# Long depthwise convolution on VectorE rewritten as a two-phase fast FIR, with the work interleaved in it re-placed

A Trainium2 kernel in raw Bass, reviewed for correctness before it was run.

## The reference

~~~python
import jax, jax.numpy as jnp
from jax import lax
import numpy as np
D_MODEL = 1024
BATCH = 1
SEQ = 2048
DEPTH = 1
D_LRU = D_MODEL // 2
D_CM = D_MODEL - D_LRU
D_MIX = D_LRU + D_CM
LRU_HEADS = 8
LRU_HEAD_DIM = D_LRU // LRU_HEADS
CM_GROUPS = 8
CONV_SHORT = 4
CONV_LONG = 31
LRU_C = 8.0
D_FF = ((8 * D_MODEL + 3 * 256 - 1) // (3 * 256)) * 256
D_IN = 2 * D_LRU + 2 * D_CM
EPS = 1e-6
kernel_name = "hymba_style_rglru_conformer_hybrid"
def rmsnorm(x, g):
    xf = x.astype(jnp.float32)
    y = xf * lax.rsqrt(jnp.mean(xf * xf, axis=-1, keepdims=True) + EPS)
    return (y * g.astype(jnp.float32)).astype(x.dtype)
def layernorm(x, g, b):
    xf = x.astype(jnp.float32)
    mu = jnp.mean(xf, axis=-1, keepdims=True)
    var = jnp.mean(jnp.square(xf - mu), axis=-1, keepdims=True)
    y = (xf - mu) * lax.rsqrt(var + EPS)
    return (y * g.astype(jnp.float32) + b.astype(jnp.float32)).astype(x.dtype)
def causal_depthwise_conv(x, w, b):
    k = w.shape[0]
    c = x.shape[-1]
    y = lax.conv_general_dilated(
        x, w[:, None, :].astype(x.dtype), window_strides=(1,), padding=[(k - 1, 0)],
        dimension_numbers=('NWC', 'WIO', 'NWC'), feature_group_count=c)
    return y + b.astype(x.dtype)
def _lru_combine(left, right):
    a_l, b_l = left
    a_r, b_r = right
    return a_l * a_r, a_r * b_l + b_r
def rg_lru(x, w_a, b_a, w_x, b_x, lam):
    bsz, s, _ = x.shape
    xh = x.reshape(bsz, s, LRU_HEADS, LRU_HEAD_DIM)
    r = jax.nn.sigmoid(jnp.einsum('bshi,hij->bshj', xh, w_a).reshape(bsz, s, D_LRU) + b_a)
    i = jax.nn.sigmoid(jnp.einsum('bshi,hij->bshj', xh, w_x).reshape(bsz, s, D_LRU) + b_x)
    log_a = -LRU_C * r.astype(jnp.float32) * jax.nn.softplus(-lam.astype(jnp.float32))
    a = jnp.exp(log_a)
    mult = jnp.sqrt(-jnp.expm1(2.0 * log_a))
    b_in = mult * (i * x).astype(jnp.float32)
    _, h = lax.associative_scan(_lru_combine, (a, b_in), axis=1)
    return h.astype(x.dtype)
def setup_inputs(seed: int = 0) -> dict:
    key = jax.random.key(seed)
    ks = jax.random.split(key, 24)
    f32 = jnp.float32
    def nrm(k, shape, fan_in, scale=1.0):
        return jax.random.normal(k, shape, f32) * (scale * fan_in ** -0.5)
    def gain(k, shape):
        return 1.0 + 0.05 * jax.random.normal(k, shape, f32)
    def bias(k, shape):
        return 0.02 * jax.random.normal(k, shape, f32)
    u = jax.random.uniform(ks[9], (DEPTH, D_LRU), f32, 0.9, 0.999)
    a0 = u ** (1.0 / LRU_C)
    lru_lambda = jnp.log(a0) - jnp.log1p(-a0)
    return {
        "x": jax.random.normal(ks[0], (BATCH, SEQ, D_MODEL), f32),
        "norm_mix": gain(ks[1], (DEPTH, D_MODEL)),
        "w_in": nrm(ks[2], (DEPTH, D_MODEL, D_IN), D_MODEL),
        "conv4_w": nrm(ks[3], (DEPTH, CONV_SHORT, D_LRU), CONV_SHORT),
        "conv4_b": bias(ks[4], (DEPTH, D_LRU)),
        "gate_a_w": nrm(ks[5], (DEPTH, LRU_HEADS, LRU_HEAD_DIM, LRU_HEAD_DIM), LRU_HEAD_DIM),
        "gate_a_b": bias(ks[6], (DEPTH, D_LRU)),
        "gate_x_w": nrm(ks[7], (DEPTH, LRU_HEADS, LRU_HEAD_DIM, LRU_HEAD_DIM), LRU_HEAD_DIM),
        "gate_x_b": bias(ks[8], (DEPTH, D_LRU)),
        "lru_lambda": lru_lambda,
        "dw31_w": nrm(ks[10], (DEPTH, CONV_LONG, D_CM), CONV_LONG),
        "dw31_b": bias(ks[11], (DEPTH, D_CM)),
        "cm_ln_g": gain(ks[12], (DEPTH, D_CM)),
        "cm_ln_b": bias(ks[13], (DEPTH, D_CM)),
        "out_norm_lru": gain(ks[14], (DEPTH, D_LRU)),
        "out_norm_cm": gain(ks[15], (DEPTH, D_CM)),
        "w_out": nrm(ks[16], (DEPTH, D_MIX, D_MODEL), D_MIX, 0.5),
        "norm_ffn": gain(ks[17], (DEPTH, D_MODEL)),
        "w_gate": nrm(ks[18], (DEPTH, D_MODEL, D_FF), D_MODEL),
        "w_up": nrm(ks[19], (DEPTH, D_MODEL, D_FF), D_MODEL),
        "w_down": nrm(ks[20], (DEPTH, D_FF, D_MODEL), D_FF, 0.5),
        "norm_final": gain(ks[21], (D_MODEL,)),
    }
def reference(x, norm_mix, w_in, conv4_w, conv4_b, gate_a_w, gate_a_b, gate_x_w, gate_x_b,
              lru_lambda, dw31_w, dw31_b, cm_ln_g, cm_ln_b, out_norm_lru, out_norm_cm,
              w_out, norm_ffn, w_gate, w_up, w_down, norm_final):
    for l in range(DEPTH):
        h = rmsnorm(x, norm_mix[l])
        proj = jnp.einsum('bsd,de->bse', h, w_in[l])
        x_lru = proj[..., :D_LRU]
        g_lru = proj[..., D_LRU:2 * D_LRU]
        v_cm = proj[..., 2 * D_LRU:2 * D_LRU + D_CM]
        g_cm = proj[..., 2 * D_LRU + D_CM:]
        c = causal_depthwise_conv(x_lru, conv4_w[l], conv4_b[l])
        y_lru = rg_lru(c, gate_a_w[l], gate_a_b[l], gate_x_w[l], gate_x_b[l], lru_lambda[l])
        y_lru = y_lru * jax.nn.gelu(g_lru)
        glu = v_cm * jax.nn.sigmoid(g_cm)
        d = causal_depthwise_conv(glu, dw31_w[l], dw31_b[l])
        y_cm = jax.nn.silu(layernorm(d, cm_ln_g[l], cm_ln_b[l]))
        y = jnp.concatenate([rmsnorm(y_lru, out_norm_lru[l]),
                             rmsnorm(y_cm, out_norm_cm[l])], axis=-1)
        x = x + jnp.einsum('bse,ed->bsd', y, w_out[l])
        h = rmsnorm(x, norm_ffn[l])
        f = jax.nn.silu(jnp.einsum('bsd,df->bsf', h, w_gate[l])) * jnp.einsum('bsd,df->bsf', h, w_up[l])
        x = x + jnp.einsum('bsf,fd->bsd', f, w_down[l])
    return rmsnorm(x, norm_final)
_drawn_inputs = setup_inputs
def setup_inputs(seed=0):
    import zlib
    import numpy as np
    out = dict(_drawn_inputs(seed))
    spreads = {}
    factors = {'gate_a_b': 8.0,
     'gate_x_b': 8.0,
     'dw31_b': 4.316,
     'cm_ln_g': 2.988,
     'cm_ln_b': 8.0,
     'out_norm_lru': 4.092,
     'out_norm_cm': 3.473,
     'norm_ffn': 3.088}
    for name, (base, spread) in spreads.items():
        noise = np.random.default_rng([zlib.crc32(name.encode()), seed]).standard_normal(out[name].shape)
        drawn = base * np.exp(spread * noise) if base else spread * noise
        out[name] = __import__('jax').numpy.asarray(drawn.astype(out[name].dtype))
    for name, factor in factors.items():
        out[name] = (out[name] * factor).astype(out[name].dtype)
    return out
~~~

## The kernel before

This version passed the check below.

Parts that the change does not touch are left out, as marked.

~~~python
from contextlib import ExitStack
import concourse.bass as bass
from concourse import mybir
ALU = mybir.AluOpType
ACT = mybir.ActivationFunctionType
F32 = mybir.dt.float32
F32R = mybir.dt.float32r
BF16 = mybir.dt.bfloat16
P = 128
TILE = 512
KIB = 1024
EPS = 1e-6
LRU_C = 8.0
SCRATCH = 1024
def hybrid_block(nc, x, norm_mix, w_in, conv4_w, conv4_b, gate_a_w, gate_a_b, gate_x_w, gate_x_b,
                 lru_lambda, dw31_w, dw31_b, cm_ln_g, cm_ln_b, out_norm_lru, out_norm_cm,
                 w_out, norm_ffn, w_gate, w_up, w_down, norm_final, out):
    S, D = x.shape[1], x.shape[2]
    CH = conv4_b.shape[1]
    NJ = CH // P
    KD = D // P
    KH = KD // 2
    F = w_gate.shape[2]
    TAPS4, TAPS31 = conv4_w.shape[1], dw31_w.shape[1]
    HALF = 2 * TILE
    NH = S // HALF
    NS = HALF // TILE
    NT = S // P
    TPH = HALF // P
    UNITS = NH * NJ
    PPAIRS = 2 * UNITS
    FI = F // P // 2
    WOQ = KD // 2
    HD = gate_a_w.shape[2]
# ... lines 35 to 43 left out
    R_DW, R_DWB = 0, TAPS31
    R_C4 = R_DWB + 1
    R_C4B = R_C4 + TAPS4
    R_BA, R_BX, R_LAM, R_LNG, R_LNB, R_ONL, R_ONC = range(R_C4B + 1, R_C4B + 8)
    NR = R_ONC + 1
    d_scr = nc.dram_tensor("d_scr", [NJ, P, S], F32).ap()
    y_scr = nc.dram_tensor("y_scr", [NJ, P, S], F32).ap()
    h2_scr = nc.dram_tensor("h2_scr", [NH, P, KD, HALF], F32).ap()
    hs_scr = nc.dram_tensor("hs_scr", [4, P, KD // 2, TILE], F32).ap()
    f_scr = nc.dram_tensor("f_scr", [8, FI, P, NH, TILE], F32).ap()
    x2_scr = nc.dram_tensor("x2_scr", [NT, P, D], F32).ap()
    with ExitStack() as ctx:
# ... lines 56 to 58 left out
        def sem(name):
            return ctx.enter_context(nc.semaphore(name))
# ... lines 61 to 88 left out
        junk2 = at("junk2", [P, D], BF16, 214 * KIB)
        w_hi = [at(f"w_hi{s}", [P, 2, KD, P], F32R, (64 + 16 * s) * KIB) for s in range(2)]
        w_lo = [at(f"w_lo{s}", [P, 2, KD, P], F32R, (72 + 16 * s) * KIB) for s in range(2)]
        gel = [at(f"gel{s}", [P, HALF], F32, (96 + 4 * s) * KIB) for s in range(2)]
        cv = [at(f"cv{s}", [P, HALF], F32, (104 + 4 * s) * KIB) for s in range(2)]
        c_hi = at("c_hi", [P, HALF], F32R, 112 * KIB)
        c_lo = at("c_lo", [P, HALF], F32R, 116 * KIB)
        prod = [at(f"prod{n}", [P, HALF], F32, o * KIB) for n, o in enumerate((180, 112))]
        gw_hi = at("gw_hi", [P, NJ, 2, P], F32R, 120 * KIB)
        gw_lo = at("gw_lo", [P, NJ, 2, P], F32R, 124 * KIB)
        w_raw = [at(f"w_raw{s}", [P, 2, KD, P], F32, o * KIB) for s, o in enumerate((128, 136, 200, 208))]
        h2t = [at(f"h2t{s}", [P, KD, P], F32, (136 + 4 * s) * KIB) for s in range(2)]
        uw = at("uw", [P, HALF], F32, 144 * KIB)
        su = at("su", [P, HALF], F32, 148 * KIB)
        ib = at("ib", [P, HALF], F32, 152 * KIB)
        sg = at("sg", [P, HALF], F32, 156 * KIB)
        dst = [at(f"dst{s}", [P, HALF], F32, (160 + 4 * s) * KIB) for s in range(2)]
        y_raw = [at(f"y_raw{n}", [P, KD, P], F32, o * KIB) for n, o in enumerate((90, 112, 144, 148, 156))]
        y_hi = [at(f"y_hi{n}", [P, KD, P], F32R, o * KIB) for n, o in enumerate((104, 120, 152, 160, 164))]
        y_lo = [at(f"y_lo{n}", [P, KD, P], F32R, o * KIB) for n, o in enumerate((96, 124, 156, 164, 180))]
        xt = [at(f"xt{s}", [P, D], F32, o * KIB) for s, o in enumerate((168, 172, 176, 160, 164))]
        gw_raw = at("gw_raw", [P, NJ, 2, P], F32, 180 * KIB)
        xl = at("xl", [P, HALF + 32], F32, 184 * KIB)
        glu = [at(f"glu{s}", [P, HALF + 32], F32, 184 * KIB + 4224 * (1 + s)) for s in range(2)]
        row = [at(f"row{n}", [P, D], F32, (168 + 4 * n) * KIB) for n in range(4)]
        nd = [at(f"nd{m}", [P, NJ, TILE], F32, o * KIB) for m, o in enumerate((168, 64, 144, 64))]
        nrs = [at(f"nrs{m}", [P, TILE], F32, o * KIB) for m, o in enumerate((176, 88, 94, 88))]
        ny = [at(f"ny{m}", [P, NJ, TILE], F32, o * KIB) for m, o in enumerate((200, 72, 152, 72))]
        nsq = [at(f"nsq{m}", [P, NJ, TILE], F32, o * KIB) for m, o in enumerate((208, 80, 160, 80))]
        g_row = at("g_row", [P, D], F32, 204 * KIB)
        hn = [at(f"hn{s}", [P, D], F32, (208 + 4 * s) * KIB) for s in range(2)]
        junk = at("junk", [P, D], BF16, 216 * KIB)
        o = 218 * KIB
        def small(name, n, dt=F32):
            nonlocal o
            t = at(name, [P, n], dt, o)
            o += (4 * n + 31) // 32 * 32
            return t
        ident = small("ident", P)
        mean_w = small("mean_w", P)
        par = small("par", NJ * NR)
        rate = small("rate", NJ)
        rate2 = small("rate2", NJ)
        sp = [small(f"sp{n}", NJ) for n in range(4)]
        ssq = small("ssq", NT)
        rstd = small("rstd", NT)
        rms = small("rms", 2 * NT)
        xh = small("xh", NJ * PAD4)
        gh = small("gh", NJ * PAD31)
        hl = small("hl", NJ)
        eps = small("eps", 1)
        two = small("two", 1)
        assert base + o <= nc.sbuf_usable_end, (base, o)
        par_rows = hn[0]
        DOWN_ORDER = (5, 2, 3, 4, 1, 6, 7)
        WD = {1: ((0, 0), (1, 1), ALU.add), 2: ((0, 0),), 3: ((0, 1), (1, 1), ALU.subtract),
              4: ((1, 0), (0, 0), ALU.subtract), 5: ((1, 1),), 6: ((0, 0), (0, 1), ALU.add), 7: ((1, 0), (1, 1), ALU.add)}
        PLUS, MINUS = ALU.add, ALU.subtract
        TO = {1: ((0, 0, PLUS), (1, 1, PLUS)), 2: ((1, 0, PLUS), (1, 1, MINUS)), 3: ((0, 1, PLUS), (1, 1, PLUS)),
              4: ((0, 0, PLUS), (1, 0, PLUS)), 5: ((0, 0, MINUS), (0, 1, PLUS)), 6: ((1, 1, PLUS),), 7: ((0, 0, PLUS),)}
        CHUNKS = ((0, 2), (2, 4), (4, 5), (5, 7), (7, 9), (9, 11))
        assert CHUNKS[-1][1] == FI
        SPP = len(CHUNKS)
        STEPS = [(p, k) for p in range(7) for k in range(SPP)]
        def step_chunks(j):
            return CHUNKS[STEPS[j][1]]
        def loads(j):
            return sum(1 + len(WD[DOWN_ORDER[STEPS[i][0]]][:2]) for i in range(j % 2, j + 1, 2))
        def wd_sums(j):
            return sum(len(WD[DOWN_ORDER[STEPS[i][0]]]) > 1 for i in range(j + 1))
        NB = 8
        DONE_PER = SPP - 1 + NB
# ... lines 161 to 167 left out
        last_row = x2[row_tile(NB - 1, 0)]
        def col(j, r):
            return par[:, j * NR + r:j * NR + r + 1]
        ps = [ctx.enter_context(nc.psum_tensor(f"ps{b}", [P, TILE], F32)) for b in range(4)]
        acc = ctx.enter_context(nc.psum_tensor("acc", [P, HALF], F32))
        ps += [acc[:, 0:TILE], acc[:, TILE:HALF]]
        ps += [ctx.enter_context(nc.psum_tensor(f"ps{b}", [P, TILE], F32)) for b in (6, 7)]
# ... lines 175 to 265 left out
        s_fst = [sem(f"f_stored{n}") for n in range(7)]
        s_fsp = sem("f_sums_of_three")
        s_fsd = sem("f_sums_with_21")
        s_qld = sem("quad_loaded")
        s_qs = sem("quad_summed")
        s_qst = sem("quad_stored")
        s_dld = [sem(f"down_operands_loaded{n}") for n in range(2)]
        s_dhi = sem("down_hi_ready")
        s_dlo = sem("down_lo_ready")
        s_down = sem("down_done")
        s_downf = sem("down_read")
        s_x2ld = [sem(f"x2_loaded{r}") for r in range(2)]
        s_fsq = sem("final_row_ready")
        s_ost = sem("out_stored")
        MH = 2 * FI
        MATS = NH * MH
        QUADS = (1, 3, 5, 7)
        N0 = NJ + 1
        SCAN_AT, CENTRE_AT, LATE_AT = 22, 16, 27
        W_OUT_AT = (11, 12, 13, 14)
        CENTRE_AT_LAST, ROW_AT = 15, (17, 23)
        X_NORM_AT = (7, 8, 9, 10, 12, 13, 14, 15)
        X_LO_AT = (9, 10, 11, 12, 14, 15, 16, 17)
        SHORT_AT, C_LOW_AT = 11, 12
        SCAN_AT_LAST = 12
        NORM_STEP = {2: 3, 3: 5}
        DIRECT = (TPH // 2, TPH // 2 + 1)
        TURNED = {3: (0, 1), 4: (2, 3)}
        TURN_FIRST = {(1, 0, 0): 0, (1, 0, 4): 1, (1, 1, 0): 2, (1, 1, 4): 3}
        TURN_REST_FIRST = {(0, 0, 0): 4, (0, 0, 3): 5, (0, 0, 6): 6, (0, 1, 1): 7}
        TURN_REST = {(0, 0, 1): 4, (0, 0, 5): 5, (0, 1, 1): 6, (0, 1, 5): 7}
        GATES_REST = (0, 0, 5)
        NORM_BETWEEN = (0, 1, 2)
        LOAD_AT, SUM_AT = 9, (11, 12)
        A_LO_POOL = {(0, 0): 1, (0, 1): 2, (0, 6): 3}
        A_LO_DVE = {(0, 2): 1, (0, 3): 2, (0, 4): 3, (0, 5): 4}
        A_LO_DVE.update({(1, n): 5 + n for n in range(7)})
        def copied(m, what):
            return 3 * m + {"y": 1, "p5": 2, "u2": 3}[what]
        def summed_quarter(m, what):
            return 3 * m + {"11": 1, "12": 2, "22": 3}[what]
        def xb(g):
            return g if g < 5 else g - 5 if g < TPH else g % 3
# ... lines 309 to 315 left out
        FOLDS = [(0, "mean"), (0, "lru"), (0, "var"), (1, "var"), (1, "cm")]
# ... lines 317 to 321 left out
        AUX_USES = NT + NS * UNITS
# ... lines 323 to 330 left out
        def _(sp_):
# ... lines 332 to 346 left out
            def store_d(u):
                h, j = divmod(u, NJ)
                sp_.wait_ge(s_conv31, u + 1)
                sp_.dma_start(d_scr[j, :, h * HALF:(h + 1) * HALF], dst[u % 2][:, :]).then_inc(s_dst[u % 2], 16)
            def store_y(u):
                h, j = divmod(u, NJ)
# ... lines 353 to 382 left out
            def units_stored(n):
                for s in range(2):
                    sp_.wait_ge(s_dst[s], 16 * n // 2)
                    sp_.wait_ge(s_yst[s], 16 * n // 2)
            def load_w_out(n):
# ... lines 388 to 397 left out
            def load_y(w):
# ... lines 399 to 406 left out
                sp_.dma_start(y_raw[yb(w)][:, 0:NJ], y_scr[:, :, cols].rearrange("j p s -> p j s")).then_inc(s_yl[w % 2], 16)
                sp_.dma_start(y_raw[yb(w)][:, NJ:KD], d_scr[:, :, cols].rearrange("j p s -> p j s")).then_inc(s_yl[w % 2], 16)
            def load_residual(w):
                if w >= 4:
# ... lines 411 to 434 left out
            for u in range(UNITS):
# ... lines 436 to 440 left out
                elif u == UNITS - 1:
# ... lines 442 to 446 left out
                    sp_.wait_ge(s_yswst[0], 16)
                    sp_.wait_ge(s_glu, (NS + 1) * UNITS)
                    load_y(0)
                else:
# ... lines 451 to 860 left out
        def _(act):
            a = nc.scalar
            steps = [0]
            def step(ins):
                steps[0] += 1
                ins.then_inc(s_act, 1)
                act.wait_ge(s_act, steps[0])
            def split_hi(q):
                act.wait_ge(s_w[q % 2], 32 * (q // 2 + 1))
# ... lines 870 to 872 left out
            def x_std(g):
                act.wait_ge(*x_loaded(g))
                step(a.activation(junk[:, :], xt[xb(g)][:, :], ACT.Square, accum_out=ssq[:, g:g + 1]))
                a.activation(rstd[:, g:g + 1], ssq[:, g:g + 1], ACT.Sqrt, bias=eps[:, 0:1], scale=1.0 / D).then_inc(s_std, 1)
            def x_hi(g):
                i = g % TPH
# ... lines 879 to 892 left out
            def norm_std(m, bank):
                act.wait_ge(s_var, m + 1)
                a.activation(nrs[m][:, :], ps[bank], ACT.Sqrt, bias=eps[:, 0:1]).then_inc(s_nstd, 1)
            def norm_rms_lru(m, bank):
                act.wait_ge(s_rm2, m + 1)
                a.activation(rms[:, 8 * m:8 * m + 8:2], ps[bank][:, 0:4], ACT.Sqrt, bias=eps[:, 0:1]).then_inc(s_rsty, 1)
            def norm_rms_cm(m, bank):
                act.wait_ge(s_rm1, m + 1)
                a.activation(rms[:, 8 * m + 1:8 * m + 8:2], ps[bank][:, 0:4], ACT.Sqrt, bias=eps[:, 0:1]).then_inc(s_rsts, 1)
            def norm_swish(m, between=None, turned=None):
                act.wait_ge(s_dn, m + 1)
# ... lines 904 to 912 left out
            def evacuate(u, st, first):
                s = u % 2
                cols = slice(st * TILE, (st + 1) * TILE)
                done = 2 * u + (1 if first else 2)
                act.wait_ge(s_pair[2 * st], done)
                if first:
                    if st == 0 and u >= 2:
                        act.wait_ge(s_conv31, u - 1)
                        act.wait_ge(s_glu, (NS + 1) * (u - 1))
                    a.copy(glu[s][:, PAD31 + st * TILE:PAD31 + (st + 1) * TILE], ps[2 * st]).then_inc(s_free[2 * st], 1)
                else:
                    if st == 0 and u >= 1:
                        act.wait_ge(s_prod, (TAPS4 - 1) * u)
                    a.copy(xl[:, PAD4 + st * TILE:PAD4 + (st + 1) * TILE], ps[2 * st]).then_inc(s_free[2 * st], 1)
                    if st == NS - 1:
                        tap0(u)
                        if u < UNITS - 1:
                            short_product(u, 1)
                            short_product(u, 2)
                act.wait_ge(s_pair[2 * st + 1], done)
                if first:
                    if u >= 1:
                        act.wait_ge(s_glu, (NS + 1) * (u - 1) + st + 1)
                    a.activation(sg[:, cols], ps[2 * st + 1], ACT.Sigmoid).then_inc(s_free[2 * st + 1], 1)
                else:
# ... lines 938 to 953 left out
            def short_product(u, k):
# ... lines 955 to 959 left out
                if k == 2 and u >= 1:
                    act.wait_ge(s_aux_done[1], aux_g(u - 1, NS - 1) + 1)
                if k == 3:
                    act.wait_ge(s_cadd, 2 * u + 1)
                a.activation(prod[(k - 1) % 2][:, :], xl[:, k:k + HALF], ACT.Copy, scale=col(u % NJ, R_C4 + k)
                             ).then_inc(s_prod, 1)
            def gates(u, tiles=range(NS)):
                j = u % NJ
                for st in tiles:
                    cols = slice(st * TILE, (st + 1) * TILE)
                    act.wait_ge(s_aux_done[0], aux_g(u, st) + 1)
                    if st == 0 and u >= 1:
                        act.wait_ge(s_h, u)
                    a.activation(uw[:, cols], ps[6], ACT.Sigmoid, bias=col(j, R_BA)).then_inc(s_rr, 1)
                    act.wait_ge(s_aux_done[1], aux_g(u, st) + 1)
                    if st == 0 and u >= 1:
                        act.wait_ge(s_ic, u)
                    a.activation(ib[:, cols], ps[7], ACT.Sigmoid, bias=col(j, R_BX)).then_inc(s_ir, 1)
            def gate_functions(u):
                j = u % NJ
                act.wait_ge(s_rr, NS * (u + 1))
                if u == 0:
                    act.wait_ge(s_rate, 3)
                a.activation(su[:, :], uw[:, :], ACT.Tanh, scale=rate[:, j:j + 1]).then_inc(s_te, 1)
                step(a.activation(uw[:, :], uw[:, :], ACT.Exp, scale=rate2[:, j:j + 1]))
                a.activation(uw[:, :], uw[:, :], ACT.Identity, bias=1.0).then_inc(s_te, 1)
            def two_minus(u):
                act.wait_ge(s_p, u + 1)
                a.activation(su[:, :], uw[:, :], ACT.Identity, scale=-1.0, bias=two[:, 0:1]).then_inc(s_two, 1)
            def root(u):
                act.wait_ge(s_q, u + 1)
                a.activation(su[:, :], su[:, :], ACT.Sqrt).then_inc(s_root, 1)
                a.activation(uw[:, :], uw[:, :], ACT.Identity, scale=-1.0, bias=1.0).then_inc(s_a, 1)
            def w_out_hi(n):
                act.wait_ge(*w_out_loaded(n))
                if n == 0:
                    act.wait_ge(s_pair[3], PPAIRS)
                for e in range(2):
                    ins = a.activation(wo_hi[:, 2 * n + e], w_raw[n][:, e].rearrange("p k c -> p (k c)"),
                                       ACT.Copy, scale=w_out_gain(2 * n + e))
                ins.then_inc(s_whi, 1)
            def c_split(u):
                act.wait_ge(s_conv4, u + 1)
                if u >= 1:
                    act.wait_ge(s_aux_done[1], aux_g(u - 1, NS - 1) + 1)
                a.copy(c_hi[:, :], cv[u % 2][:, :]).then_inc(s_chi, 1)
            act.wait_ge(s_init, 9)
# ... lines 1007 to 1065 left out
                    squares_lru(0)
                    squares_cm(0)
                if u == N0 + 1:
                    norm_std(0, 7)
                    norm_rms_lru(0, 6)
                if u == N0 + 2:
                    norm_rms_cm(0, 6)
            def y_split(w):
                act.wait_ge(s_yl[w % 2], 32 * (w // 2 + 1))
                if w >= 3:
                    act.wait_ge(s_out[3], w - 1)
                if w in DIRECT:
                    act.wait_ge(s_ysw, 2 * NJ)
                    cols = slice((w - DIRECT[0]) * P, (w - DIRECT[0] + 1) * P)
                    a.copy(y_hi[yb(w)][:, 0:NJ], y_raw[yb(w)][:, 0:NJ])
                    a.copy(y_hi[yb(w)][:, NJ:KD], nd[1][:, :, cols]).then_inc(s_yhi, 1)
                else:
                    a.copy(y_hi[yb(w)][:, :, :], y_raw[yb(w)][:, :, :]).then_inc(s_yhi, 1)
            act.wait_ge(s_dst[1], 16 * (UNITS // 2 - 1))
            y_split(0)
            w_out_hi(1)
            w_out_hi(2)
            gates(UNITS - 1, range(1))
            w_out_hi(3)
            gates(UNITS - 1, range(1, NS))
            gate_functions(UNITS - 1)
            y_split(1)
            squares_lru(1)
            squares_cm(1)
            act.wait_ge(s_fin, UNITS - 1)
            y_split(2)
            two_minus(UNITS - 1)
            root(UNITS - 1)
            norm_rms_lru(1, 7)
            norm_std(1, 6)
            def h2_copy(w):
                if w == 0:
# ... lines 1103 to 1163 left out
            BANK_Y, BANK_Z, BANK_X = ps[4], ps[0], (ps[5], ps[1])
# ... lines 1165 to 1282 left out
            step(a.activation(junk2[:, 0:TILE], last_row[:, TILE:D], ACT.Square, accum_out=ssq[:, 0:1]))
            a.activation(rms[:, 0:1], ssq[:, 0:1], ACT.Identity, bias=eps[:, 0:1], scale=1.0 / D).then_inc(s_std2, 1)
            for e in range(NB - 1):
                final_row(e, 0)
# ... lines 1287 to 1293 left out
        def _(dve):
            v = nc.vector
            steps = [0]
            def step(ins):
                steps[0] += 1
                ins.then_inc(s_dve, 1)
                dve.wait_ge(s_dve, steps[0])
            def x_norm(g):
                dve.wait_ge(s_std, g + 1)
                step(v.reciprocal(rstd[:, g:g + 1], rstd[:, g:g + 1]))
                if g == 0:
                    dve.wait_ge(s_gmix, 16)
                v.scalar_tensor_tensor(out=xt[xb(g)][:, :], in0=xt[xb(g)][:, :], scalar=rstd[:, g:g + 1],
                                       in1=g_row[:, :], op0=ALU.mult, op1=ALU.mult).then_inc(s_xn, 1)
            def x_lo(g):
                i = g % TPH
                for b in range(2):
                    dve.wait_ge(s_hhi, 2 * g + b + 1)
                    cols = slice(i * P, (i + 1) * P)
                    v.tensor_tensor(h_lo[:, 4 * b:4 * b + 4, cols], ps[6 + b].rearrange("p (k s) -> p k s", k=4),
                                    f32(h_hi[:, 4 * b:4 * b + 4, cols]), ALU.subtract).then_inc(s_hlo, 1)
            def parameters():
                dve.wait_ge(s_part, 1)
                v.tensor_copy(par[:, :], ps[3][:, 0:NJ * NR]).then_inc(s_parc, 1)
            def decay_input():
                dve.wait_ge(s_parc, 1)
# ... lines 1320 to 1322 left out
            def decay_rate():
# ... lines 1324 to 1327 left out
                step(v.reciprocal(z[:, :], z[:, :]))
                step(v.tensor_tensor(z[:, :], z[:, :], e[:, :], ALU.mult))
                step(v.tensor_tensor(z2[:, :], z[:, :], z[:, :], ALU.mult))
                top = 10
                step(v.tensor_scalar(poly[:, :], z2[:, :], 1.0 / (2 * top + 1), 1.0 / (2 * top - 1), ALU.mult, ALU.add))
                for n in range(top - 2, -1, -1):
                    step(v.tensor_tensor(poly[:, :], poly[:, :], z2[:, :], ALU.mult))
                    step(v.tensor_scalar(poly[:, :], poly[:, :], 1.0 / (2 * n + 1), None, ALU.add))
                step(v.tensor_tensor(poly[:, :], poly[:, :], z[:, :], ALU.mult))
                step(v.tensor_scalar(z2[:, :], lam, -1.0, 0.0, ALU.mult, ALU.max))
                step(v.scalar_tensor_tensor(out=poly[:, :], in0=poly[:, :], scalar=2.0, in1=z2[:, :],
                                            op0=ALU.mult, op1=ALU.add))
                v.tensor_scalar(rate[:, :], poly[:, :], LRU_C / 2, None, ALU.mult).then_inc(s_rate, 1)
                v.tensor_scalar(rate2[:, :], poly[:, :], -LRU_C, None, ALU.mult).then_inc(s_rate, 1)
            def gate_weights_lo():
                dve.wait_ge(s_gws, 1)
                v.tensor_tensor(gw_lo[:, :, :, :], gw_raw[:, :, :, :], f32(gw_hi[:, :, :, :]), ALU.subtract
                                ).then_inc(s_gws, 1)
            for g in range(3):
                x_norm(g)
            x_lo(0)
            x_lo(1)
            for g in range(3, TPH):
                x_norm(g)
                x_lo(g - 1)
                if g == 6:
                    parameters()
            x_lo(TPH - 1)
            decay_input()
            decay_rate()
            gate_weights_lo()
            def norm_centre(m, bank):
                dve.wait_ge(s_mean, m + 1)
                v.tensor_tensor(nd[m][:, :, :], nd[m][:, :, :], ps[bank][:, None, :].broadcast_to([P, NJ, TILE]),
                                ALU.subtract).then_inc(s_dc, 1)
            def norm_scale(m):
                dve.wait_ge(s_nstd, m + 1)
                step(v.reciprocal(nrs[m][:, :], nrs[m][:, :]))
                dve.wait_ge(s_sq, m + 1)
                v.tensor_tensor(nd[m][:, :, :], nd[m][:, :, :], nrs[m][:, None, :].broadcast_to([P, NJ, TILE]),
                                ALU.mult).then_inc(s_dn, 1)
            def norm_rms(m):
                dve.wait_ge(s_rsty, m + 1)
                dve.wait_ge(s_rsts, m + 1)
                v.reciprocal(rms[:, 8 * m:8 * m + 8], rms[:, 8 * m:8 * m + 8]).then_inc(s_rms, 1)
            def scan(u):
                h, j = divmod(u, NJ)
                s = u % 2
                dve.wait_ge(s_sic, u + 1)
# ... lines 1377 to 1379 left out
                v.tensor_tensor_scan(cv[s][:, :], uw[:, :], su[:, :], 0.0 if h == 0 else hl[:, j:j + 1],
                                     ALU.mult, ALU.add).then_inc(s_h, 1)
                if h == 0:
                    dve.wait_ge(s_h, u + 1)
                    v.tensor_copy(hl[:, j:j + 1], cv[s][:, HALF - 1:HALF]).then_inc(s_hl, 1)
            def w_out_lo(n):
                dve.wait_ge(s_whi, PPAIRS + n + 1)
                for e in range(2):
                    k = 2 * n + e
                    ins = v.scalar_tensor_tensor(out=wo_lo[:, k], in0=w_raw[n][:, e].rearrange("p k c -> p (k c)"),
                                                 scalar=w_out_gain(k), in1=f32(wo_hi[:, k]),
                                                 op0=ALU.mult, op1=ALU.subtract)
                ins.then_inc(s_wlo, 1)
            def add_row(w, between=None):
                if w == 4:
                    norm_rms(1)
# ... lines 1396 to 1399 left out
                for group in range(2):
                    if group and between:
                        between()
                    for dh in range(2):
                        e = 2 * group + dh
                        cols = slice(dh * TILE, (dh + 1) * TILE)
                        dve.wait_ge(s_out[e], w + 1)
                        if group:
                            dve.wait_ge(s_outf[dh], w + 1)
                        v.scalar_tensor_tensor(out=line[:, cols], in0=ps[e],
                                               scalar=rms[:, 2 * w + group:2 * w + group + 1],
                                               in1=line[:, cols], op0=ALU.mult, op1=ALU.add).then_inc(s_outf[e], 1)
            def short_taps(u):
                c = cv[u % 2]
                dve.wait_ge(s_tap0, u + 1)
                for k in range(1, TAPS4):
                    ins = v.scalar_tensor_tensor(out=c[:, :], in0=xl[:, k:k + HALF], scalar=col(u % NJ, R_C4 + k),
                                                 in1=c[:, :], op0=ALU.mult, op1=ALU.add)
                    if k < TAPS4 - 1:
                        step(ins)
                ins.then_inc(s_conv4, 1)
            def c_low(u):
                dve.wait_ge(s_chi, u + 1)
                v.tensor_tensor(c_lo[:, :], cv[u % 2][:, :], f32(c_hi[:, :]), ALU.subtract).then_inc(s_clo, 1)
            def conv31(u):
                j = u % NJ
                t = glu[u % 2]
                last = 0
                for k in range(TAPS31):
                    place = k
                    if u == NJ - 1:
                        for g in range(TPH):
                            if place == X_NORM_AT[g]:
                                x_norm(TPH + g)
                            if place == X_LO_AT[g]:
                                x_lo(TPH + g)
                    if place == CENTRE_AT and u == N0:
                        norm_centre(0, 6)
                    if u == UNITS - 1 and place == SHORT_AT:
                        short_taps(u)
                    if u == UNITS - 1 and place == C_LOW_AT:
                        c_low(u)
                    if u >= 1 and place == (SCAN_AT_LAST if u == UNITS - 1 else SCAN_AT):
                        scan(u - 1)
                    if u == UNITS - 1 and place == ROW_AT[0]:
                        norm_rms(0)
                        add_row(0)
                    if u == UNITS - 1 and place == ROW_AT[1]:
                        add_row(1)
                    if u == UNITS - 1 and place == CENTRE_AT_LAST:
                        norm_centre(1, 3)
                    if u == UNITS - 1 and place in W_OUT_AT:
                        w_out_lo(W_OUT_AT.index(place))
                    if place == LATE_AT:
                        if u == N0 + 1:
                            norm_scale(0)
                    if k == 0:
                        dve.wait_ge(s_glu, (NS + 1) * (u + 1))
                        if u >= 1:
                            dve.wait_ge(s_conv31, u)
                        ins = v.tensor_scalar(acc[:, :], t[:, 0:HALF], col(j, R_DW), col(j, R_DWB), ALU.mult, ALU.add)
                    else:
                        dve.wait_ge(s_dve, last)
                        if k == TAPS31 - 1 and u >= 2:
                            dve.wait_ge(s_dst[u % 2], 16 * (u // 2))
                        into = dst[u % 2] if k == TAPS31 - 1 else acc
                        ins = v.scalar_tensor_tensor(out=into[:, :], in0=t[:, k:k + HALF], scalar=col(j, R_DW + k),
                                                     in1=acc[:, :], op0=ALU.mult, op1=ALU.add)
                    if k == TAPS31 - 1:
                        ins.then_inc(s_conv31, 1)
                    else:
                        steps[0] += 1
                        last = steps[0]
                        ins.then_inc(s_dve, 1)
            for u in range(UNITS):
                conv31(u)
            scan(UNITS - 1)
            def a_low(h, n):
                dve.wait_ge(s_ahi, 7 * h + n + 1)
                v.tensor_tensor(a_lo[n][:, :, :], a_raw[n][:, :, :], f32(a_hi[n][:, :, :]), ALU.subtract
                                ).then_inc(s_alo_dve, 1)
            def first_half_sum(n):
                into, x1, op, x2_ = ((2, 5, ALU.add, 6), (5, 1, ALU.subtract, 5), (3, 2, ALU.subtract, 1),
                                     (4, 0, ALU.subtract, 3))[n]
                if n == 0:
                    dve.wait_ge(s_a0, 64)
                else:
                    dve.wait_ge(s_sum0, n)
                v.tensor_tensor(a_raw[into][:, :, :], a_raw[x1][:, :, :], a_raw[x2_][:, :, :], op
                                ).then_inc(s_sum0, 1)
            def weight_sum(m, b, n, loaded=None):
                t, raw = t_sum[b], m_raw[b]
# ... lines 1492 to 1496 left out
                in0, in1 = ((raw[:, 3], raw[:, 1]), (raw[:, 2], raw[:, 3]), (raw[:, 2], t[:, 0]),
                            (raw[:, 0], t[:, 1]))[n]
                v.tensor_tensor(into, in0, in1, ALU.subtract).then_inc(s_t, 1)
            def first_weight_sums():
                for n in range(4):
                    weight_sum(0, 0, n, 1)
                a_low(0, 2)
            def row_scaled(w):
# ... lines 1505 to 1512 left out
                v.scalar_tensor_tensor(out=hn[w % 2][:, :], in0=row[w % 4][:, :], scalar=rstd[:, w:w + 1],
                                       in1=g_row[:, :], op0=ALU.mult, op1=ALU.mult).then_inc(s_hn, 1)
            def norm_between(w):
                for m, first in NORM_STEP.items():
# ... lines 1517 to 1539 left out
            BANK_X = (ps[5], ps[1])
            def sum11(m, i, b, first=False):
                dve.wait_ge(s_pr[1], m + 1)
                dve.wait_ge(s_copy, copied(m, "y"))
                if not b and not first:
                    dve.wait_ge(s_fst[2], 16 * i)
                    dve.wait_ge(s_fsp, 3 * i - 1)
                    dve.wait_ge(s_fsd, 2 * i - 1)
                v.tensor_tensor(y2s[:, :] if b else gt[:, 0, 0:TILE], y2s[:, :], BANK_X[b], ALU.add).then_inc(s_c, 1)
            def sum12(m, i, b, first=False):
                dve.wait_ge(s_pr[4], m + 1)
                dve.wait_ge(s_copy, copied(m, "u2"))
                if not b and not first:
                    dve.wait_ge(s_fsp, 3 * i)
                v.tensor_tensor(u2s[:, :] if b else gt[:, 1, 0:TILE], u2s[:, :], ps[0], ALU.add).then_inc(s_c, 1)
            def sum22(m, i, b, first=False):
                dve.wait_ge(s_pr[5], m + 1)
# ... lines 1557 to 1563 left out
            def hidden21(i):
                tile = gt[:, 0, TILE:HALF]
                dve.wait_ge(s_pr[6], 2 * i + 2)
                dve.wait_ge(s_silu, 4 * i + 4)
                v.tensor_tensor(tile, tile, BANK_X[1], ALU.mult).then_inc(s_f21, 1)
            def f_sum6(i, first=False):
                dve.wait_ge(s_f21, i + 1)
                dve.wait_ge(s_fm, 3 * i + 1)
                if not first:
                    dve.wait_ge(s_fst[5], 16 * i)
                v.tensor_tensor(fs[:, 3], gt[:, 0, TILE:HALF], gt[:, 0, 0:TILE], ALU.subtract).then_inc(s_fsd, 1)
            def f_sum(n, i, first=False):
                into, c, st, op = ((0, 1, 1, ALU.add), (1, 1, 0, ALU.add), (2, 1, 1, ALU.subtract))[n]
                one = gt[:, 1, 0:TILE] if n == 2 else gt[:, 0, 0:TILE]
                dve.wait_ge(s_fm, 3 * i + 3)
                if not first:
                    dve.wait_ge(s_fst[(0, 4, 6)[n]], 16 * i)
                v.tensor_tensor(fs[:, into], one, gt[:, c, st * TILE:(st + 1) * TILE], op).then_inc(s_fsp, 1)
            def f_sum2(i, first=False):
                dve.wait_ge(s_fm, 3 * i + 3)
                if not first:
                    dve.wait_ge(s_fst[1], 16 * i)
                v.tensor_tensor(fs[:, 4], gt[:, 0, TILE:HALF], gt[:, 1, TILE:HALF], ALU.add).then_inc(s_fsd, 1)
            def matrix_block(m, i, b, first=False, count=None, last=False, early=(), between=(), late=(), second=False):
                if first and not b:
                    sum11(m, i, b, first)
# ... lines 1590 to 1648 left out
            DOWN = (2, 3, 6, 7, 4, 5, 0, 1)
# ... lines 1650 to 1656 left out
            def down_sums(p, e):
# ... lines 1658 to 1661 left out
                for n, (r, dh, op) in enumerate(TO[m]):
                    tile = x2[row_tile(e, r)][:, dh * TILE:(dh + 1) * TILE]
                    ins = v.tensor_tensor(tile, tile, ps[DOWN[e]], op)
                ins.then_inc(s_downf, 1)
            def final_row(e, r):
                n = NB * (1 - r) + e
# ... lines 1668 to 1672 left out
                v.scalar_tensor_tensor(out=tile[:, :], in0=tile[:, :], scalar=rstd[:, n:n + 1], in1=gfin[:, :],
                                       op0=ALU.mult, op1=ALU.mult).then_inc(s_fsq, 1)
            for j, (p, k) in enumerate(STEPS):
                if j + 2 < len(STEPS):
# ... lines 1677 to 1685 left out
            dve.wait_ge(s_std2, NT + NB + 1)
            v.tensor_tensor(last_row[:, TILE:D], last_row[:, TILE:D], gfin[:, TILE:D], ALU.mult).then_inc(s_fsq, 1)
            for e in range(NB):
                down_sums(6, e)
# ... lines 1690 to 1694 left out
            v.scalar_tensor_tensor(out=last_row[:, 0:TILE], in0=last_row[:, 0:TILE], scalar=rstd[:, NT - 1:NT],
                                   in1=gfin[:, 0:TILE], op0=ALU.mult, op1=ALU.mult).then_inc(s_fsq, 1)
        @block.tensor
        def _(pe):
# ... lines 1699 to 1707 left out
            def pair(whi, wlo, hhi, hlo, used, tile_ready=None, turn=None):
                for st in range(NS):
# ... lines 1710 to 1712 left out
                    for e in range(2):
                        if used is not None:
                            pe.wait_ge(s_free[2 * st + e], used)
                        product(ps[2 * st + e],
                                (lambda k: whi[:, e, k], lambda k: wlo[:, e, k]),
                                (lambda k: hhi[:, k, cols], lambda k: hlo[:, k, cols]),
                                range(KD), before=turn and (lambda k: turn(st, e, k))).then_inc(s_pair[2 * st + e], 1)
            def turn_x(g):
                pe.wait_ge(s_xn, g + 1)
# ... lines 1722 to 1884 left out
            BANKS = [[ps[4], ps[5], ps[0], ps[5], ps[0], ps[5], ps[5]], [ps[4], ps[1], ps[0], ps[1], ps[0], ps[1], ps[1]]]
# ... lines 1886 to 1938 left out
            DOWN = (2, 3, 6, 7, 4, 5, 0, 1)
# ... lines 1940 to 1968 left out
_INS = ["x", "norm_mix", "w_in", "conv4_w", "conv4_b", "gate_a_w", "gate_a_b", "gate_x_w", "gate_x_b",
        "lru_lambda", "dw31_w", "dw31_b", "cm_ln_g", "cm_ln_b", "out_norm_lru", "out_norm_cm", "w_out",
        "norm_ffn", "w_gate", "w_up", "w_down", "norm_final"]
def kernel(**inputs):
# ... lines 1973 to 1977 left out
    for name in _INS:
        a = np.ascontiguousarray(inputs[name])
        arrays[f"in_{name}"] = a
        args.append(nc.dram_tensor(f"in_{name}", a.shape, mybir.dt.from_np(a.dtype), kind="ExternalInput").ap())
    shape = inputs["x"].shape
    args.append(nc.dram_tensor("out_block", shape, F32, kind="ExternalOutput").ap())
# ... lines 1984 to 1987 left out
~~~

## The change

The 31-tap causal convolution costs 31 full-width VectorE passes per unit. The rewrite splits input and taps into even and odd phases and computes three half-width filters: even taps on even samples, odd taps on odd samples, and summed taps on summed samples. It recombines them into even and odd outputs, carrying one odd-phase value per channel block across the sequence halves. The other VectorE work is moved into a `beside` helper with new places, and one projection buffer moves because the convolution output is now written earlier.

~~~diff
--- before.py
+++ after.py
@@ -103,14 +103,15 @@
         ib = at("ib", [P, HALF], F32, 152 * KIB)
         sg = at("sg", [P, HALF], F32, 156 * KIB)
         dst = [at(f"dst{s}", [P, HALF], F32, (160 + 4 * s) * KIB) for s in range(2)]
         y_raw = [at(f"y_raw{n}", [P, KD, P], F32, o * KIB) for n, o in enumerate((90, 112, 144, 148, 156))]
-        y_hi = [at(f"y_hi{n}", [P, KD, P], F32R, o * KIB) for n, o in enumerate((104, 120, 152, 160, 164))]
+        y_hi = [at(f"y_hi{n}", [P, KD, P], F32R, int(o * KIB)) for n, o in enumerate((104, 120, 152, 160, 188.125))]
         y_lo = [at(f"y_lo{n}", [P, KD, P], F32R, o * KIB) for n, o in enumerate((96, 124, 156, 164, 180))]
         xt = [at(f"xt{s}", [P, D], F32, o * KIB) for s, o in enumerate((168, 172, 176, 160, 164))]
         gw_raw = at("gw_raw", [P, NJ, 2, P], F32, 180 * KIB)
         xl = at("xl", [P, HALF + 32], F32, 184 * KIB)
         glu = [at(f"glu{s}", [P, HALF + 32], F32, 184 * KIB + 4224 * (1 + s)) for s in range(2)]
+        xs = at("xs", [P, TILE + 16], F32, 197 * KIB)
         row = [at(f"row{n}", [P, D], F32, (168 + 4 * n) * KIB) for n in range(4)]
         nd = [at(f"nd{m}", [P, NJ, TILE], F32, o * KIB) for m, o in enumerate((168, 64, 144, 64))]
         nrs = [at(f"nrs{m}", [P, TILE], F32, o * KIB) for m, o in enumerate((176, 88, 94, 88))]
         ny = [at(f"ny{m}", [P, NJ, TILE], F32, o * KIB) for m, o in enumerate((200, 72, 152, 72))]
@@ -135,8 +136,10 @@
         rms = small("rms", 2 * NT)
         xh = small("xh", NJ * PAD4)
         gh = small("gh", NJ * PAD31)
         hl = small("hl", NJ)
+        pair_w = small("pair_w", NJ * (TAPS31 // 2 + 1))
+        odd_halo = small("odd_halo", NJ)
         eps = small("eps", 1)
         two = small("two", 1)
         assert base + o <= nc.sbuf_usable_end, (base, o)
         par_rows = hn[0]
@@ -280,15 +283,18 @@
         MH = 2 * FI
         MATS = NH * MH
         QUADS = (1, 3, 5, 7)
         N0 = NJ + 1
-        SCAN_AT, CENTRE_AT, LATE_AT = 22, 16, 27
-        W_OUT_AT = (11, 12, 13, 14)
-        CENTRE_AT_LAST, ROW_AT = 15, (17, 23)
+        EVENS = TAPS31 // 2 + 1
+        SUMS_AT, SPLIT_AT = 8, EVENS
+        CONV_END = EVENS + 1 + EVENS // 2
+        SCAN_AT, CENTRE_AT, LATE_AT = CONV_END, 16, CONV_END
+        W_OUT_AT = (17, 18, 20, 21)
+        CENTRE_AT_LAST, ROW_AT = 21, (23, CONV_END)
         X_NORM_AT = (7, 8, 9, 10, 12, 13, 14, 15)
         X_LO_AT = (9, 10, 11, 12, 14, 15, 16, 17)
-        SHORT_AT, C_LOW_AT = 11, 12
-        SCAN_AT_LAST = 12
+        SHORT_AT, C_LOW_AT = 16, 18
+        SCAN_AT_LAST = 19
         NORM_STEP = {2: 3, 3: 5}
         DIRECT = (TPH // 2, TPH // 2 + 1)
         TURNED = {3: (0, 1), 4: (2, 3)}
         TURN_FIRST = {(1, 0, 0): 0, (1, 0, 4): 1, (1, 1, 0): 2, (1, 1, 4): 3}
@@ -1080,9 +1086,9 @@
                     a.copy(y_hi[yb(w)][:, 0:NJ], y_raw[yb(w)][:, 0:NJ])
                     a.copy(y_hi[yb(w)][:, NJ:KD], nd[1][:, :, cols]).then_inc(s_yhi, 1)
                 else:
                     a.copy(y_hi[yb(w)][:, :, :], y_raw[yb(w)][:, :, :]).then_inc(s_yhi, 1)
-            act.wait_ge(s_dst[1], 16 * (UNITS // 2 - 1))
+            act.wait_ge(s_conv31, UNITS - 1)
             y_split(0)
             w_out_hi(1)
             w_out_hi(2)
             gates(UNITS - 1, range(1))
@@ -1342,8 +1348,15 @@
             def gate_weights_lo():
                 dve.wait_ge(s_gws, 1)
                 v.tensor_tensor(gw_lo[:, :, :, :], gw_raw[:, :, :, :], f32(gw_hi[:, :, :, :]), ALU.subtract
                                 ).then_inc(s_gws, 1)
+            def pair_weights():
+                taps = par[:, :].rearrange("p (j r) -> p j r", r=NR)
+                pairs = pair_w[:, :].rearrange("p (j k) -> p j k", k=EVENS)
+                step(v.memset(odd_halo[:, :], 0.0))
+                step(v.tensor_copy(pairs[:, :, 0:1], taps[:, :, R_DW:R_DW + 1]))
+                step(v.tensor_tensor(pairs[:, :, 1:EVENS], taps[:, :, R_DW + 2:R_DW + TAPS31:2],
+                                     taps[:, :, R_DW + 1:R_DW + TAPS31 - 1:2], ALU.add))
             for g in range(3):
                 x_norm(g)
             x_lo(0)
             x_lo(1)
@@ -1354,8 +1367,9 @@
                     parameters()
             x_lo(TPH - 1)
             decay_input()
             decay_rate()
+            pair_weights()
             gate_weights_lo()
             def norm_centre(m, bank):
                 dve.wait_ge(s_mean, m + 1)
                 v.tensor_tensor(nd[m][:, :, :], nd[m][:, :, :], ps[bank][:, None, :].broadcast_to([P, NJ, TILE]),
@@ -1420,58 +1434,97 @@
                 ins.then_inc(s_conv4, 1)
             def c_low(u):
                 dve.wait_ge(s_chi, u + 1)
                 v.tensor_tensor(c_lo[:, :], cv[u % 2][:, :], f32(c_hi[:, :]), ALU.subtract).then_inc(s_clo, 1)
+            def beside(u, place):
+                if u == NJ - 1:
+                    for g in range(TPH):
+                        if place == X_NORM_AT[g]:
+                            x_norm(TPH + g)
+                        if place == X_LO_AT[g]:
+                            x_lo(TPH + g)
+                if place == CENTRE_AT and u == N0:
+                    norm_centre(0, 6)
+                if u == UNITS - 1 and place == SHORT_AT:
+                    short_taps(u)
+                if u == UNITS - 1 and place == C_LOW_AT:
+                    c_low(u)
+                if u >= 1 and place == (SCAN_AT_LAST if u == UNITS - 1 else SCAN_AT):
+                    scan(u - 1)
+                if u == UNITS - 1 and place == ROW_AT[0]:
+                    norm_rms(0)
+                    add_row(0)
+                if u == UNITS - 1 and place == ROW_AT[1]:
+                    add_row(1)
+                if u == UNITS - 1 and place == CENTRE_AT_LAST:
+                    norm_centre(1, 3)
+                if u == UNITS - 1 and place in W_OUT_AT:
+                    w_out_lo(W_OUT_AT.index(place))
+                if u == N0 + 1 and place == LATE_AT:
+                    norm_scale(0)
             def conv31(u):
-                j = u % NJ
-                t = glu[u % 2]
-                last = 0
-                for k in range(TAPS31):
-                    place = k
-                    if u == NJ - 1:
-                        for g in range(TPH):
-                            if place == X_NORM_AT[g]:
-                                x_norm(TPH + g)
-                            if place == X_LO_AT[g]:
-                                x_lo(TPH + g)
-                    if place == CENTRE_AT and u == N0:
-                        norm_centre(0, 6)
-                    if u == UNITS - 1 and place == SHORT_AT:
-                        short_taps(u)
-                    if u == UNITS - 1 and place == C_LOW_AT:
-                        c_low(u)
-                    if u >= 1 and place == (SCAN_AT_LAST if u == UNITS - 1 else SCAN_AT):
-                        scan(u - 1)
-                    if u == UNITS - 1 and place == ROW_AT[0]:
-                        norm_rms(0)
-                        add_row(0)
-                    if u == UNITS - 1 and place == ROW_AT[1]:
-                        add_row(1)
-                    if u == UNITS - 1 and place == CENTRE_AT_LAST:
-                        norm_centre(1, 3)
-                    if u == UNITS - 1 and place in W_OUT_AT:
-                        w_out_lo(W_OUT_AT.index(place))
-                    if place == LATE_AT:
-                        if u == N0 + 1:
-                            norm_scale(0)
-                    if k == 0:
-                        dve.wait_ge(s_glu, (NS + 1) * (u + 1))
-                        if u >= 1:
-                            dve.wait_ge(s_conv31, u)
-                        ins = v.tensor_scalar(acc[:, :], t[:, 0:HALF], col(j, R_DW), col(j, R_DWB), ALU.mult, ALU.add)
+                h, j = divmod(u, NJ)
+                t, d = glu[u % 2], dst[u % 2]
+                even, odd = ps[4], ps[5]
+                bias = col(j, R_DWB)
+                done = {}
+                def counted(name, ins):
+                    steps[0] += 1
+                    done[name] = steps[0]
+                    ins.then_inc(s_dve, 1)
+                dve.wait_ge(s_glu, (NS + 1) * (u + 1))
+                if u >= 1:
+                    dve.wait_ge(s_conv31, u)
+                for n in range(EVENS):
+                    beside(u, n)
+                    k = 2 * n
+                    if n == SUMS_AT:
+                        counted("sums", v.tensor_tensor(xs[:, 0:TILE + EVENS - 1], t[:, 0:HALF + TAPS31 - 1:2],
+                                                        t[:, 1:HALF + TAPS31 - 1:2], ALU.add))
+                    if n == 0:
+                        counted("even", v.tensor_scalar(even, t[:, 0:HALF:2], col(j, R_DW), None, ALU.mult))
+                        counted("odd", v.tensor_scalar(odd, t[:, 3:3 + HALF:2], col(j, R_DW + 1), None, ALU.mult))
+                        continue
+                    dve.wait_ge(s_dve, done["even"])
+                    counted("even", v.scalar_tensor_tensor(out=even, in0=t[:, k:k + HALF:2], scalar=col(j, R_DW + k),
+                                                           in1=even, op0=ALU.mult, op1=ALU.add))
+                    if k + 1 < TAPS31:
+                        dve.wait_ge(s_dve, done["odd"])
+                        into = d[:, 1:HALF:2] if k + 2 == TAPS31 - 1 else odd
+                        if into is not odd and u >= 2:
+                            dve.wait_ge(s_dst[u % 2], 16 * (u // 2))
+                        counted("odd", v.scalar_tensor_tensor(out=into, in0=t[:, k + 3:k + 3 + HALF:2],
+                                                              scalar=col(j, R_DW + k + 1), in1=odd,
+                                                              op0=ALU.mult, op1=ALU.add))
+                beside(u, SPLIT_AT)
+                dve.wait_ge(s_dve, done["even"])
+                v.scalar_tensor_tensor(out=d[:, 2:HALF:2], in0=even[:, 1:TILE], scalar=bias, in1=d[:, 1:HALF - 1:2],
+                                       op0=ALU.add, op1=ALU.add)
+                counted("first", v.scalar_tensor_tensor(out=d[:, 0:1], in0=even[:, 0:1], scalar=bias,
+                                                        in1=odd_halo[:, j:j + 1], op0=ALU.add, op1=ALU.add))
+                dve.wait_ge(s_dve, done["first"])
+                if h == 0:
+                    v.tensor_copy(odd_halo[:, j:j + 1], d[:, HALF - 1:HALF])
+                counted("both", v.scalar_tensor_tensor(out=even, in0=even, scalar=bias, in1=d[:, 1:HALF:2],
+                                                       op0=ALU.subtract, op1=ALU.add))
+                weight = lambda k: pair_w[:, j * EVENS + k:j * EVENS + k + 1]
+                for n in range(EVENS // 2):
+                    beside(u, EVENS + 1 + n)
+                    k = 2 * n
+                    dve.wait_ge(s_dve, done["even" if n else "both"])
+                    counted("even", v.scalar_tensor_tensor(out=even, in0=xs[:, k:k + TILE], scalar=weight(k), in1=even,
+                                                           op0=ALU.mult, op1=ALU.add if n else ALU.subtract))
+                    if n == 0:
+                        counted("odd", v.tensor_scalar(odd, xs[:, 1:1 + TILE], weight(1), None, ALU.mult))
                     else:
-                        dve.wait_ge(s_dve, last)
-                        if k == TAPS31 - 1 and u >= 2:
-                            dve.wait_ge(s_dst[u % 2], 16 * (u // 2))
-                        into = dst[u % 2] if k == TAPS31 - 1 else acc
-                        ins = v.scalar_tensor_tensor(out=into[:, :], in0=t[:, k:k + HALF], scalar=col(j, R_DW + k),
-                                                     in1=acc[:, :], op0=ALU.mult, op1=ALU.add)
-                    if k == TAPS31 - 1:
-                        ins.then_inc(s_conv31, 1)
-                    else:
-                        steps[0] += 1
-                        last = steps[0]
-                        ins.then_inc(s_dve, 1)
+                        dve.wait_ge(s_dve, done["odd"])
+                        counted("odd", v.scalar_tensor_tensor(out=d[:, 1:HALF:2] if k + 2 == EVENS else odd,
+                                                              in0=xs[:, k + 1:k + 1 + TILE],
+                                                              scalar=weight(k + 1), in1=odd,
+                                                              op0=ALU.mult, op1=ALU.add))
+                dve.wait_ge(s_dve, done["odd"])
+                v.tensor_tensor(d[:, 1:HALF:2], even, d[:, 1:HALF:2], ALU.add).then_inc(s_conv31, 1)
+                beside(u, CONV_END)
             for u in range(UNITS):
                 conv31(u)
             scan(UNITS - 1)
             def a_low(h, n):
~~~

## The check

The check is the build for the chip, then a run in the instruction-level simulator with its race detector on. The run must end, and the outputs must be finite and agree with the reference within bounds. The ways it can end:

A. it passes
B. a data race: two accesses to the same memory (SBUF, PSUM or DRAM) that nothing orders, a PSUM bank conflict among them
C. a semaphore race: a wait that different increments can meet, or an increment or clear that is not ordered with a wait and can change what the wait sees
D. deadlock or hang: instructions wait on each other for ever, whether the build finds the cycle, the simulator stops, or the run times out
E. NaN or inf turns up in an output or on the way
F. wrong values: finite, but they differ from the reference by more than the check allows
G. a read of memory that was never written or still holds another tile's data, or an access out of bounds
H. the build refuses the kernel: no space, an operand or instruction that the hardware rules do not allow, or a check of the builder such as low-precision accumulation
I. the chip stops the program with an error

## The review, before the run

**Algebra.** Write E[i]=t[2i], O[i]=t[2i+1].
- The first loop gives even[m]=A[m]=Σw[2n]E[m+n]. The start at `t[:, 3:...]` gives odd[m]=B[m+1], where B[m]=Σw[2n+1]O[m+n].
- Even outputs are A[m]+B[m]+bias, read from `d[:, 1:HALF - 1:2]` (511 elements) into `d[:, 2:HALF:2]` (511).
- Column 0 needs B[0]. It is zero in half 0 and the earlier half's B[512] in half 1, which is what `odd_halo` copies from `d[:, HALF - 1:HALF]`.
- With pw[0]=w[0] and pw[k]=w[2k]+w[2k-1], Σpw·S = A[m]+B[m+1]+y_odd[m].
- `even` becomes A−bias+B', then pw0·S−even restores +bias. The final add gives y_odd with the right sign.

**Bounds and initialisation.**
- The highest read of t is index 31+1022=1053, the last valid column if the halo is 30 wide.
- Both `xs` inputs have 527 elements. `xs` holds 528, and the last read ends at 527.
- `pair_w` fills 1+15 of 16 entries per block. `odd_halo` is memset first.

**VectorE self-ordering.**
- Each accumulator step waits on its own predecessor through `done`.
- The split waits for even n=15, counted after odd n=14, so d's odd columns are complete.
- The uncounted halo copy precedes counted "both". The overwrite of d's odd columns at k=14 waits on a later count.
- Other code already signals only the last of several instructions (`w_out_hi`), so in-order completion is the established assumption.
- `xs`, `even` and `odd` are reused only after `dve.wait_ge(s_conv31, u)`.

**PSUM.** `even` and `odd` are the old two acc banks, live over the same span. Each instruction has at most one PSUM tensor input, as the Trainium skill's PSUM page requires.

**dst written earlier.**
- The `s_dst` wait moved to n=14, ahead of the write, with the same value.
- It now precedes the scan, but it needs only the store of unit u−2. Nothing visible makes that store depend on scan(u−1).

**Moved y_hi[4].**
- 188.125 KiB is exactly glu[0] (184 KiB+4224). glu[0]'s last reader is conv31(6).
- `act.wait_ge(s_conv31, UNITS - 1)` waits for seven increments, so that read is over before `y_split(0)`.
- Later loads over that area ordered on `s_conv31` reaching 8 are also safe. add_row(0) at place 23 waits on all four `s_out` before the last increment.

**xs placement.** It spans 197–199.06 KiB. glu[1] ends at 196.375 and the next shown buffers start at 200. FFN buffers in omitted lines may cover it. A load ordered after unit 7's `s_conv31` increment is ordered after the last reads of glu[1] and of xs.

**Places.**
- 0–15, 16, 17–24 and 25 are each visited once, so no work is dropped. The x_lo places still reach 17.
- Unit 7 runs short 16, w_out 17, c_low and w_out 18, scan 19, w_out 20, centre then w_out 21, rows 23 and 25.
- `w_out_lo(3)` needs ScalarE's `gates(7, range(1))`, which needs c_low(7) and scan(6). Both come earlier.
- `w_out_lo(1)` now precedes scan(6). Its producer follows `y_split(0)` and comes before any visible `s_h` ≥ 7 wait. SP order there is hidden.
- Centre now precedes `w_out_lo(3)`. The mean sits in ps[3], which the out row also uses, so PE must produce it before that row's last bank.
- For units 1–6 scan moves after the conv signal. Its consumers shown wait on `s_h`, and norm_scale's on `s_dn`.

**Space.** 288 bytes of small tiles are added. The end is about 221.03 KiB plus base, guarded by the assert.

**Numerics.** Everything is fp32 with mild cancellation in odd outputs, a small constant factor of rounding error.

**Least trusted.** The new unit-7 order against hidden SP and PE programs, and hidden buffers near 188–199 KiB.

A 0.80, B 0.07, C 0.01, D 0.06, E 0.01, F 0.03, G 0.01, H 0.01, I 0.00

Forecast: A

## The result

The version passed the check.

## An earlier try

An earlier version of this change gave wrong values:

~~~text
output 0 (1, 2048, 1024): relative error 6.615e-01 (under 2e-2 is asked for); farthest at (0, 1461, 140): -2.0251996517181396 for 1.751603603363037
~~~

From that version to this one:

~~~diff
--- before.py
+++ after.py
@@ -1476,29 +1476,29 @@
                     dve.wait_ge(s_conv31, u)
                 for n in range(EVENS):
                     beside(u, n)
                     k = 2 * n
                     if n == SUMS_AT:
                         counted("sums", v.tensor_tensor(xs[:, 0:TILE + EVENS - 1], t[:, 0:HALF + TAPS31 - 1:2],
                                                         t[:, 1:HALF + TAPS31 - 1:2], ALU.add))
                     if n == 0:
                         counted("even", v.tensor_scalar(even, t[:, 0:HALF:2], col(j, R_DW), None, ALU.mult))
-                        counted("odd", v.tensor_scalar(odd, t[:, 2:2 + HALF:2], col(j, R_DW + 1), None, ALU.mult))
+                        counted("odd", v.tensor_scalar(odd, t[:, 3:3 + HALF:2], col(j, R_DW + 1), None, ALU.mult))
                         continue
                     dve.wait_ge(s_dve, done["even"])
                     counted("even", v.scalar_tensor_tensor(out=even, in0=t[:, k:k + HALF:2], scalar=col(j, R_DW + k),
                                                            in1=even, op0=ALU.mult, op1=ALU.add))
                     if k + 1 < TAPS31:
                         dve.wait_ge(s_dve, done["odd"])
                         into = d[:, 1:HALF:2] if k + 2 == TAPS31 - 1 else odd
                         if into is not odd and u >= 2:
                             dve.wait_ge(s_dst[u % 2], 16 * (u // 2))
-                        counted("odd", v.scalar_tensor_tensor(out=into, in0=t[:, k + 2:k + 2 + HALF:2],
+                        counted("odd", v.scalar_tensor_tensor(out=into, in0=t[:, k + 3:k + 3 + HALF:2],
                                                               scalar=col(j, R_DW + k + 1), in1=odd,
                                                               op0=ALU.mult, op1=ALU.add))
                 beside(u, SPLIT_AT)
                 dve.wait_ge(s_dve, done["even"])
                 v.scalar_tensor_tensor(out=d[:, 2:HALF:2], in0=even[:, 1:TILE], scalar=bias, in1=d[:, 1:HALF - 1:2],
                                        op0=ALU.add, op1=ALU.add)
                 counted("first", v.scalar_tensor_tensor(out=d[:, 0:1], in0=even[:, 0:1], scalar=bias,
                                                         in1=odd_halo[:, j:j + 1], op0=ALU.add, op1=ALU.add))
                 dve.wait_ge(s_dve, done["first"])
~~~

## Which parts matter

Each of these was run through the same check:

- the change without its part at lines 1084 to 1084 (from `act.wait_ge(s_dst[1], 16 * (UNITS // 2 - 1))`) of the kernel before: passed the check
- the change without its part at lines 1358 to 1473 (from `gate_weights_lo()`) of the kernel before: passed the check

## Why

The change is a decomposition plus a re-placement, and both hold. With E[i]=t[2i] and O[i]=t[2i+1], the old loop computed y[i] as the sum of w[k]·t[i+k] plus the bias.

**The odd phase, decided by the earlier try.**
- `even` accumulates A[m], the sum of w[2n]·E[m+n].
- `odd` must hold B[m+1], the sum of w[2n+1]·O[m+1+n]. Sample O[m+1+n] sits at column 2m+(2n+3), so with k=2n the slice must start at k+3.
- The code reads `t[:, 3:3 + HALF:2]` first and `t[:, k + 3:k + 3 + HALF:2]` afterwards.
- The earlier try started at 2 and k+2, which are even samples. In even outputs the odd taps then met t[2m+2n] instead of t[2m+2n+1]. In odd outputs the subtraction left them on t[2m+2n+3] instead of t[2m+2n+2].
- No access went out of bounds and no ordering changed. Only the comparison caught it, with a relative error of 6.615e-01 against 2e-2. The two start offsets are the only difference shown between that try and the passing version.

**Recombination.**
- With pair weights w[2k]+w[2k-1], the filter over E+O gives A[m]+B[m+1]+y_odd[m].
- `op0=ALU.subtract, op1=ALU.add` leaves A−bias+B'. The first product then subtracts that, so the bias returns with the right sign. A plus bias there would leave odd outputs two biases low (not run).

**Edges.**
- The highest column read is 31+1022=1053, inside a tile of `HALF + 32` columns.
- Each `xs` input has 527 elements.
- Column 0 needs B[0]. It is zero in the first half by `v.memset(odd_halo[:, :], 0.0)`, and in the second half it is the value copied from `d[:, HALF - 1:HALF]`. Without the copy, column 0 of the second half would be wrong (not run).

**Reuse of d's odd columns.**
- They hold B' until "both" has read them, and are rewritten in the trip with n=7 of the last loop (k=14, `k + 2 == EVENS`).
- Trip 0 waits on `done["both"]` and each trip waits on the counts before it, so the overwrite comes after every reader.
- Dropping the wait on "both" would expose `even`, which the first product reads (not run).

**dst written sooner.**
- The wait `dve.wait_ge(s_dst[u % 2], 16 * (u // 2))` moved with the first write of d, to k=28. Left at the end of the unit, it would let the odd phase overwrite a tile still being stored (not run).

**Layout and places.**
- The run that leaves out lines 1358 to 1473 keeps the moved `y_hi` buffer and the new place constants but uses the old tap loop. It passed. The new places and the moved `y_hi` address therefore also pass under the old convolution. That run never writes `xs`, so it says nothing about the address of `xs`.

**The ScalarE wait.**
- The run that keeps `act.wait_ge(s_dst[1], 16 * (UNITS // 2 - 1))` also passed. The new wait on `s_conv31` is therefore not what this check depends on.
- Which slot `y_split(0)` writes is in omitted lines. Part of another edge that keeps ScalarE off `glu[0]` is shown. In unit N0 + 1 = 6 `norm_scale(0)` now runs at `CONV_END`, after the taps of conv31(6), and `norm_swish` waits on its `s_dn`. The load that `y_split(0)` waits for is issued after `sp_.wait_ge(s_yswst[0], 16)`. The lines that would join these two parts are omitted.

The evidence does not settle whether moving `y_hi` was required, since no run keeps the old address with the new convolution.

## On a chip

Up to two instructions per unit carry no count of their own: the write of `d[:, 2:HALF:2]`, and in the first half the `odd_halo` copy. They are covered only by a later counted VectorE instruction, and the Trainium skill's VectorE page ("VectorE: DVE Perf Modes") warns that its pipeline drain is not a data-visibility fence. The same page reports that a semaphore or one VectorE instruction in between removed the stale read it measured, and here several waited-for instructions stand before any reader or overwrite. This kernel's case was not run on a chip. Nothing shown gives a speed on a chip either.

## The review in hindsight

The forecast of A was right. The deciding step was the algebra: the review worked out that a start at 3 yields B[m+1] and checked both recombinations and the bias sign. That is the spot where the earlier try went wrong, with a start at 2.

One step was right but should not be read as more than it says. The review says of `act.wait_ge(s_conv31, UNITS - 1)` that "that read is over before `y_split(0)`", and offers it as the protection of the moved buffer. That is sound whichever slot `y_split(0)` writes, because the wait stands ahead of it. The run with the old `s_dst[1]` wait also passed, so the line is not shown to be needed; the review claimed only that it is enough.

It named the new unit-7 order and hidden buffers near 188–199 KiB as least trusted, giving B 0.07 and D 0.06. The passing run answers both for the simulator, and the run with the old tap loop shows that the places and the moved `y_hi` address pass with that convolution too.

## What to carry to other kernels

When a filter is split into phases, write the sample index of each slice start and derive every tap's start from it. With two phases, an offset wrong by one picks the other phase; it can stay in bounds, and here it showed up only as wrong values. Follow the sign of a bias through each subtract in the recombination, and move a buffer's reuse wait to the first write whenever a result is written earlier. A passing run without a changed wait does not show that the wait can be dropped; look for the edge that orders the two accesses without it.
